# A change to a kernel

A Trainium2 kernel in raw Bass. Each change is traced through the code before it is run; then its result is given, and at the end why.

## The inputs

From the reference program:

~~~python
D_MODEL = 1024
BATCH = 1
SEQ = 512
DEPTH = 2
D_PLE = 256
D_LRU = 3 * D_MODEL // 4
D_RET = 3 * D_MODEL // 4
D_SGU = D_MODEL // 2
D_MIX = D_LRU + D_RET + D_SGU
LRU_BLOCKS = 8
LRU_BLOCK_DIM = D_LRU // LRU_BLOCKS
CONV_WIDTH = 4
LRU_C = 8.0
RET_HEADS = 6
RET_HEAD_DIM = D_RET // RET_HEADS
RET_CHUNK = 128
ROPE_BASE = 10000.0
SGU_GROUPS = 4
SGU_GROUP_DIM = D_SGU // SGU_GROUPS
SGU_CHUNK = 128
D_IN = 2 * D_LRU + 4 * D_RET + 3 * D_SGU
EPS = 1e-6
_first_inputs = first_inputs
_narrow_inputs = first_inputs
DEPTH_2 = 1
GRID_W = 64
CTX_LEN = 256
HEAD_DIM = 128
N_Q_HEADS = 4
N_KV_HEADS = 2
Q_PER_KV = N_Q_HEADS // N_KV_HEADS
ATTN_WIDTH = N_Q_HEADS * HEAD_DIM
KV_WIDTH = N_KV_HEADS * HEAD_DIM
AXIS_DIM = HEAD_DIM // 2
ROPE_THETA = 10000.0
Q_BLOCK = 128
CONV_WIDTH_2 = D_MODEL - ATTN_WIDTH
CONV_K = 3
MIX_WIDTH = ATTN_WIDTH + CONV_WIDTH_2
Q_END = ATTN_WIDTH
K_END = Q_END + KV_WIDTH
KV_END = K_END + KV_WIDTH
CB_END = KV_END + CONV_WIDTH_2
N_EXPERTS = 32
def setup_inputs(seed=0):
    out = dict(first_inputs(seed))
    for name, value in second_inputs(seed + 1).items():
        if name != "x":
            out[name + "_2"] = value
    return out
def setup_inputs(seed=0):
    import zlib
    import numpy as np
    out = dict(_drawn_inputs(seed))
    spreads = {}
    factors = {'lru_b_a': 4.919,
     'lru_b_x': 2.79,
     'g_norm2_2': 3.917,
     'g_q_2': 2.812,
     'b_router_2': 4.48,
     'b_gate_up_2': 6.141,
     'b_down_2': 22.208}
    for name, (base, spread) in spreads.items():
        noise = np.random.default_rng([zlib.crc32(name.encode()), seed]).standard_normal(out[name].shape)
        drawn = base * np.exp(spread * noise) if base else spread * noise
        out[name] = __import__('jax').numpy.asarray(drawn.astype(out[name].dtype))
    for name, factor in factors.items():
        out[name] = (out[name] * factor).astype(out[name].dtype)
    return out
~~~

## The kernel

This version passes the check below. Parts that the changes do not touch are left out, as marked.

~~~python
from contextlib import ExitStack
import numpy as np
import concourse.bass as bass
from concourse import mybir
F32 = mybir.dt.float32
F32R = mybir.dt.float32r
I32 = mybir.dt.int32
U32 = mybir.dt.uint32
ALU = mybir.AluOpType
ACT = mybir.ActivationFunctionType
AX = mybir.AxisListType
N_CONST = 6
# ... lines 13 to 15 left out
P = 128
S = 512
D = 1024
DK = D // P
ST = S // P
L = 2
LRU_T = 768 // P
LRU_BLOCK = 96
HEADS = 6
CONV = 4
SGU_G = 4
CTX = 256
QH, KVH = 4, 2
KEYS = S + CTX
KT = KEYS // P
E_N, TOP = 32, 4
DFF = 1024
LIMIT, ALPHA = 7.0, 1.702
BLOCKS = 48
LISTS = BLOCKS + 2
ACC_ROWS = S + P
UNIT = 4096
HALF = UNIT // 2
HALVES = 12
RAW, SPLIT = 6, 4
# ... lines 41 to 46 stand in the diff
    v, a, n = "V", "A", iter(range(1, 100))
    col = lambda pool, *names: [(g, True, pool, g) for g in names]
    def partial(name, count, last):
        return [(f"{name}.{q}", True, "part", next(n)) if q < count - 1 else (f"{name}.{q}", True, a, last)
                for q in range(count)]
    out = col(a, "xl0", "xl1", "xl2") + col(v, "gl0") + col(a, "xl3", "xl4", "xl5") + \
        col(v, *(f"gl{i}" for i in range(1, 6)))
    for g, count in ((0, 4), (1, 2)):
        out += [(f"lru{g}.{w}", False, a, f"i{3 * g + 2}") for w in range(2)]
        out += partial(f"v{g}", count, f"v{g}.{ST - 1}")
        out += col(v, *(f"gr{i}" for i in (range(2) if g == 0 else range(2, 6))))
    for h in range(HEADS):
        out += col(v, f"q{h}", f"k{h}")
    out += partial("vs", 4, f"vs{ST - 1}")
    out += col(v, *(f"gs{i}" for i in range(4)), *(f"u{i}" for i in range(4)))
    out += partial("wo", 16, f"w{DK - 1}")
    out += col(a, *(f"g{i}" for i in range(DK)))
    out += [(f"ple{i}", False, v, f"p{DK - 1}") for i in range(4)]
    return out, next(n) - 1
def tail_pieces():
# ... lines 67 to 136 left out
def build(nc, io):
    ctx = ExitStack()
    with ctx:
        def sb(name, shape, dt=F32):
            return ctx.enter_context(nc.sbuf_tensor(name, shape, dt))
        def sem(name):
            return ctx.enter_context(nc.semaphore(name))
        hT = sb("hT", [P, DK, S])
        ident = sb("ident", [P, P])
        ones = sb("ones", [P, P])
        before = sb("before", [P, P])
        cst = sb("cst", [P, C_END])
        brt = sb("router_bias", [P, E_N])
        cond = sb("cond", [P, DK, 2])
        tri = sb("tri", [P, P])
        par_all = sb("par_all", [P, L, NPAR])
        par = sb("par", [P, NPAR])
        par2 = sb("par2", [P, NPAR2])
        mv = sb("mv", [P, ST, 2])
        bn = sb("bn", [P, ST, 6])
        small = sb("small", [P, 64])
        ada = sb("ada", [P, 48, 2])
        coef = sb("coef", [P, 3, DK])
        list_tok = sb("slot_tokens", [P, LISTS], I32)
        list_gate = sb("slot_gates", [P, LISTS])
        lst = sb("lst", [P, 2, 2], I32)
        rows_i = sb("rows_i", [P, 2], I32)
        np_i = sb("np_i", [1, 1], I32)
        be_r = sb("be_r", [1, LISTS], I32)
        scr_size = 17700
        early = ExitStack()
        mix = early.enter_context(nc.sbuf_tensor("mix", [P, 16, S], F32))
        pieces = early.enter_context(nc.sbuf_tensor("pieces", [P, A_RAW, PIECE], F32))
        wps = early.enter_context(nc.sbuf_tensor("pieces_split", [P, A_SPLIT, 2, PIECE], F32R))
        ys = early.enter_context(nc.sbuf_tensor("y_split", [P, 2, DK, S], F32R))
        scr = early.enter_context(nc.sbuf_tensor("scr", [P, scr_size], F32))
        early.close()
        early = ExitStack()
        early.enter_context(nc.sbuf_tensor("tiles_0_3", [P, 4, S], F32))
        hcs = early.enter_context(nc.sbuf_tensor("context_split", [P, 2, DK, CTX], F32R))
# ... lines 177 to 188 stand in the diff
        xg, y_sb = xgy[:, 0:2, :], xgy[:, 2:4, :]
        b_raw = xgy[0:2 * E_N, 0:3, :].rearrange("p a b -> p (a b)")
        place = h_sb[:].rearrange("p (s k q) -> p s k q", s=2, k=TOP)
        flat = act_buf[:].rearrange("p a b -> p (a b)")
        owner = flat[:, 0:2 * TOP * 3 * LISTS].rearrange("p (s k c b) -> p s k c b", s=2, k=TOP, c=3)
        reached = flat[:, 2 * TOP * 3 * LISTS:2 * TOP * 3 * LISTS + TOP * (LISTS + 1)].rearrange("p (k b) -> p k b", k=TOP)
        at_ = 2 * TOP * 3 * LISTS + TOP * (LISTS + 1)
        first_past, rem = flat[:, at_:at_ + TOP], flat[:, at_ + TOP:at_ + 2 * TOP]
        empty = flat[:, at_ + 2 * TOP:at_ + 2 * TOP + LISTS]
        glu, thb, lin = (act_buf[:, i, :] for i in range(3))
        ps = ctx.enter_context(nc.psum_tensor("ps", [P, 8, 512], F32))
        def carve(at, *dims):
            n = int(np.prod(dims))
            assert at[0] + n <= scr_size, at
            v = scr[:, at[0]:at[0] + n]
            at[0] += n
            if len(dims) == 2:
                v = v.rearrange("p (a b) -> p a b", a=dims[0])
            return v
# ... lines 208 to 254 left out
        h2n = carve(at, ST, D)
        assert at[0] <= 6 * D
        h2_dram = nc.dram_tensor("h2_rows", [S, D], F32, kind="Internal").ap()
        acc_dram = nc.dram_tensor("acc_rows", [ACC_ROWS, D], F32, kind="Internal").ap()
# ... lines 259 to 362 left out
        ATT_SCALE = float(P) ** -0.5
        SH1, SC1, GT1, SH2, SC2, GT2 = range(0, 48, 8)
        def tail_sp(sp):
            for t in range(A_RAW, len(TAIL)):
                sp.wait_ge(*piece_done(L, t - A_RAW, tail=True))
                sp.dma_start(pieces[:, t % A_RAW, :], io["pieces"][L * NP + t]).then_inc(p_in[t % A_RAW], 16)
            bias_sp(sp)
            for t in range(ST):
                sp.wait_ge(h2n_ready, t + 1)
                sp.dma_start(h2_dram[t * P:(t + 1) * P, :], h2n[:, t, :]).then_inc(h2_out, 16)
            experts_sp(sp)
        def tail_pe(pe, mm):
# ... lines 375 to 387 left out
            def features(pool, g, name, rows, cols=S):
# ... lines 389 to 392 left out
                for k in range(DK):
                    for a, b in PRODUCTS:
                        m = mm(out, w[:, a, k, :], rows[:, b, k, :], k == 0 and a + b == 0, k == DK - 1 and a == 1)
                m.then_inc(pool.full, 1)
            def by_token(g, rows, t):
                pe.wait_ge(BA.free, BA.reusable(0, g))
                for k in range(DK):
                    w = wps[:, T_AT[f"v{k // 4}"] % A_SPLIT].rearrange("p c (k n) -> p c k n", k=4)
                    for a, b in PRODUCTS:
                        m = mm(ps[:, BA.bank(g), 0:256], rows[:, b, k, t * P:(t + 1) * P], w[:, a, k % 4, :],
                               k == 0 and a + b == 0, k == DK - 1 and a == 1)
                m.then_inc(BA.full, 1)
            def group(pool, g, pairs, out=None, cols=S):
                pe.wait_ge(pool.free, pool.reusable(0, g))
                out = ps[:, pool.bank(g), 0:cols] if out is None else out
                for j, (a, b) in enumerate(pairs):
                    m = mm(out, a, b, j == 0, j == len(pairs) - 1)
                m.then_inc(pool.full, 1)
            def sums(pool, g, first, n, free_n=True, cols=S):
                pe.wait_ge(pool.free, pool.reusable(0, g))
                for k in range(n):
                    pe.wait_ge(sq2_ready, first + k + 1)
                    m = mm(ps[:, pool.bank(g), 0:cols], ones[:], sq2[:, (first + k) % 2, 0:cols], k == 0, k == n - 1)
# ... lines 416 to 421 left out
            def modulation(j):
                g = f"ar{j}"
                pe.wait_ge(BA.free, BA.reusable(0, g))
                for c in range(4):
                    w = direct(f"ada{j}.{c}")
                    for k in range(DK):
                        m = mm(ps[0:2, BA.bank(g), c * P:(c + 1) * P], cond[:, k, :], w[:, k, :], k == 0, k == DK - 1)
# ... lines 429 to 473 left out
            def scores(n):
# ... lines 475 to 478 left out
                mm(ps[:, b, :], q, kTa[:, h // 2, 0:S], True, True)
                mm(ps[:, b + 1, 0:CTX], q, kTa[:, h // 2, S:KEYS], True, True).then_inc(sc_full, 1)
# ... lines 481 to 492 left out
            for n in range(QH * ST):
# ... lines 494 to 496 left out
                if n % ST == ST - 1:
                    h = n // ST
                    pe.wait_ge(pt_ready, n + 1)
                    for j in range(KT):
                        m = mm(ps[:, 5, :], vall[:, j, (h // 2) * P:(h // 2 + 1) * P], eT[:, j, :], j == 0, j == KT - 1)
# ... lines 502 to 512 left out
            for t in range(ST):
                for k in range(DK):
                    m = mm(ps[:, CV.bank(g), t * E_N:(t + 1) * E_N], h2T[:, k, t * P:(t + 1) * P], w[:, k, :],
# ... lines 516 to 527 left out
            for t in range(ST + 1):
                for t2 in range(min(t + 1, ST)):
                    lhs = before[:] if t2 == t else ones[:]
                    m = mm(ps[:, CV.bank(g), t * E_N:(t + 1) * E_N], lhs, chosen[:, t2, :], t2 == 0, t2 == min(t, ST - 1))
# ... lines 532 to 534 left out
            for t in range(ST):
                pe.wait_ge(onehot_ready, t + 1)
                for k in range(TOP):
                    m = mm(ps[:, CV.bank(g), 0:3 * LISTS], place[:, t % 2, k, :],
                           owner[:, t % 2, k].rearrange("p c b -> p (c b)"), t + k == 0, t + k == ST + TOP - 2)
                m.then_inc(onehot_used if t < ST - 1 else CV.full, 1)
            experts_pe(pe, mm)
        def tail_act(act, squares, root):
            sk = dict(rd=sq2_ready, fr=sq2_free)
            def copy(out, pool, g, cols=S):
                act.wait_ge(pool.full, pool.done(0, g))
                nc.scalar.activation(out, ps[:, pool.bank(g), 0:cols], ACT.Copy).then_inc(pool.free, 1)
# ... lines 547 to 549 left out
            def rows(j):
# ... lines 551 to 553 left out
                nc.scalar.activation(arow[:, j % 2, :], ps[0:2, BA.bank(f"ar{j}"), :], ACT.Copy).then_inc(arow_ready, 1)
                act.drain().then_inc(BA.free, 1)
            ahead_of = Ahead(A_SPLIT)
            def ahead(n):
                for i in ahead_of.up_to(n + A_SPLIT, len(T_SPLIT)):
                    act.wait_ge(*last_use(0, TAIL[T_SPLIT[i - A_SPLIT]]))
                    act.wait_ge(*landed(L, T_SPLIT[i]))
                    nc.scalar.activation(wps[:, i % A_SPLIT, 0], pieces[:, T_SPLIT[i] % A_RAW, :],
                                         ACT.Copy).then_inc(p_high, 1)
            def mixed_high(k):
                nc.scalar.activation(ys[:, 0, k, :], mix[:, 8 + k, :], ACT.Copy).then_inc(mixh, 1)
            root(A, "next", L - 1, 0, D, std2, ready=std2_ready, free=std2_free, per=0)
            act.drain().then_inc(A.free, 1)
            for i in range(1, A_SPLIT):
                act.wait_ge(*landed(L, i))
                nc.scalar.activation(wps[:, i, 0], pieces[:, i % A_RAW, :], ACT.Copy).then_inc(p_high, 1)
# ... lines 570 to 573 left out
            root2(BA, "cnorm", 1, D, cols=CTX)
            squares(DK, DK, lambda k: hT[:, k, :], f_ready, lambda k: k + 1, sq2, free_at=DK - 2, **sk)
            root2(BA, "xnorm", 2, D)
# ... lines 577 to 624 left out
            for n in range(QH * ST):
# ... lines 626 to 630 left out
                nc.scalar.activation(prob[:, n % 2, :], s_, ACT.Exp, bias=small[:, c:c + 1],
                                     scale=ATT_SCALE, accum_out=small[:, c + 3:c + 4]).then_inc(exp_ready, 1)
# ... lines 633 to 642 left out
            root2(CA, "norm2", 11, D)
# ... lines 644 to 654 left out
        def turned_copy(act, n):
# ... lines 656 to 658 left out
            nc.scalar.activation(eT[:, :, t * P:(t + 1) * P], src, ACT.Copy).then_inc(pt_ready, 1)
        def tail_dve(dve, inverse, rope):
# ... lines 661 to 690 left out
            for k in range(DK):
                dve.wait_ge(ch_ready, k + 1)
                nc.vector.scalar_tensor_tensor(hcs[:, 1, k, :], ctxT[:, k, :], ada[:, SH1 + k, 1:2],
                                               hcs[:, 0, k, :].bitcast(F32), ALU.add, ALU.subtract).then_inc(cmm_ready, 1)
            def shifted_low(k):
                dve.wait_ge(y2h_ready, k + 1)
                nc.vector.scalar_tensor_tensor(ys[:, 1, k, :], tmp2[:, k % 4, :], ada[:, SH1 + k, 0:1],
                                               ys[:, 0, k, :].bitcast(F32), ALU.add, ALU.subtract).then_inc(y2_ready, 1)
# ... lines 699 to 783 left out
            for t in range(ST):
                nc.vector.max_index(ix8[:, t, :].bitcast(U32), mx8[:, t, :], logits[:, t, :])
                nc.vector.tensor_scalar(gates[:, t, :], mx8[:, t, 0:TOP], mx8[:, t, 0:1], None, ALU.subtract)
# ... lines 787 to 810 left out
            nc.vector.tensor_tensor(pbase, pend, nblk, ALU.subtract)
# ... lines 812 to 831 left out
            dve.sem_inc(low, 2)
# ... lines 833 to 847 left out
            for t in range(ST):
                slot, own = slotf[:, t * TOP:(t + 1) * TOP], owner[:, t % 2]
                wide = lambda v: v.unsqueeze(2).to_broadcast([P, TOP, LISTS])
                nc.vector.tensor_tensor(reached, edges, slot.unsqueeze(2).to_broadcast([P, TOP, LISTS + 1]), ALU.is_le)
# ... lines 852 to 854 left out
                nc.vector.reduce_sum(first_past, reached, AX.X)
                nc.vector.tensor_tensor(own[:, :, 0, :], reached[:, :, 0:LISTS], reached[:, :, 1:LISTS + 1], ALU.subtract)
                dve.drain()
                nc.vector.scalar_tensor_tensor(rem, first_past, -float(P), slot, ALU.mult, ALU.add)
                nc.vector.tensor_tensor(own[:, :, 1, :], own[:, :, 0, :], wide(token[:, t, :]), ALU.mult)
                nc.vector.tensor_tensor(own[:, :, 2, :], own[:, :, 0, :], wide(gates[:, t, :]), ALU.mult)
                dve.drain()
                nc.vector.tensor_tensor(place[:, t % 2], cst[:, C_NEG:C_TOKEN].unsqueeze(1).to_broadcast([P, TOP, P]),
                                        rem.unsqueeze(2).to_broadcast([P, TOP, P]), ALU.is_equal)
                dve.drain().then_inc(onehot_ready, 1)
            x = full(CV, "lists")[:, 0:3 * LISTS].rearrange("p (c b) -> p c b", c=3)
            nc.vector.tensor_scalar(empty, x[:, 0, :], -1.0, 1.0, ALU.mult, ALU.add)
            nc.vector.tensor_copy(list_gate[:], x[:, 2, :])
            dve.drain()
            nc.vector.scalar_tensor_tensor(list_tok[:], empty, q_(par2, "dump"), x[:, 1, :], ALU.mult, ALU.add)
            dve.drain().then_inc(list_ready, 1)
            dve.sem_inc(CV.free, 1)
            experts_dve(dve)
        raw_in = [sem(f"half_in{j}") for j in range(RAW)]
# ... lines 874 to 879 stand in the diff
        glu_ready, th2_ready, act_ready = sem("glu_ready"), sem("tanh_ready"), sem("act_ready")
        ye_ready, scattered = sem("ye_ready"), sem("scattered")
# ... lines 882 to 887 stand in the diff
        def raw_landed(b, p):
            at_ = FIRST + p
            before_ = sum(1 for m in (0, 1) if m % RAW == at_ % RAW and m < at_)
            before_ += sum(1 for m in range(FIRST, at_) if m % RAW == at_ % RAW)
            return raw_in[at_ % RAW], 16 * (2 * b + before_ + 1)
        def bias_sp(sp):
            sp.wait_ge(CV.full, CV.done(0, "w7"))
            for i in range(2):
                sp.dma_start(b_raw[i * E_N:(i + 1) * E_N, :], io["b_moe"]).then_inc(bias_in, 16)
        def bias_act(act):
            act.wait_ge(bias_in, 32)
            nc.scalar.activation(b_split[0:2 * E_N, :], b_raw, ACT.Copy).then_inc(bias_high, 1)
        def bias_pool(pool):
            pool.drain()
            nc.gpsimd.memset(b_split[2 * E_N:P, :].bitcast(F32), 0.0)
            pool.drain()
            pool.wait_ge(bias_high, 1)
            nc.gpsimd.tensor_tensor(b_split[E_N:2 * E_N, :], b_raw[E_N:2 * E_N, :],
                                    b_split[E_N:2 * E_N, :].bitcast(F32), ALU.subtract).then_inc(bias_split, 1)
            pool.drain()
            nc.gpsimd.memset(xgy[:], 0.0)
            pool.drain()
        def experts_sp(sp):
            sp.wait_ge(be_ready, 1)
            n = block_pairs(sp)
            sp.wait_ge(CV.full, CV.done(0, "pos"))
            sp.wait_ge(CA.full, CA.n)
            def expert(b):
                return sp.value_load(be_r[0:1, bass.ds(b, 1)], min_val=0, max_val=E_N - 1)
            def load(e, n_, j, q):
                sp.dma_start(raw[:, n_ % RAW, :].unsqueeze(1),
                             io["w_moe"][bass.ds(6 * e + j, 1), :, q * HALF:(q + 1) * HALF]
                             .rearrange("a p n -> p a n")).then_inc(raw_in[n_ % RAW], 16)
            e = expert(0)
            for q in range(2):
                load(e, q, 0, q)
            with sp.Fori(0, n) as i:
                for s in range(2):
# ... lines 926 to 932 stand in the diff
            n = block_pairs(pe)
            pe.wait_ge(CA.free, CA.n + len(CA.banks))
            pe.wait_ge(CV.free, CV.n + len(CV.banks))
            def turn(src, bank):
                for j in range(4):
                    m = pe.transpose(ps[:, bank, j * P:(j + 1) * P], src[:, j * P:(j + 1) * P], ident[:])
                return m
            def turn_rows(s):
                turn(xg[:, s, 0:S], 6)
                turn(xg[:, s, S:D], 7).then_inc(t_full, 1)
            def bias(j, s):
                mm(ps[:, j, :], sel[:, s, :], b_split[:, j * S:(j + 1) * S], True, False)
            def half(n_, slot, j, q, s, inc=1):
                rows = xgT[:, s] if j < 4 else hTe[:]
                w = wsp[:, slot % SPLIT]
                pe.wait_ge(high, n_ + 1)
                for k in range(4):
                    at_ = (4 * q + k) * P
                    for part in range(2):
                        mm(ps[:, j, :], rows[:, part, at_:at_ + P], w[:, 0, k * S:(k + 1) * S], False, False)
                pe.wait_ge(low, n_ + 3)
                for k in range(4):
                    at_ = (4 * q + k) * P
# ... lines 956 to 961 stand in the diff
            pe.wait_ge(sel_ready, 1)
            bias(0, 0)
            pe.wait_ge(t_out, 1)
            half(0, 0, 0, 0, 0)
            half(1, 1, 0, 1, 0, inc=3)
            with pe.Fori(0, n) as i:
                for s in range(2):
# ... lines 969 to 975 stand in the diff
                    pe.wait_ge(xg_in[1 - s], 16 * (i + s) + 16)
                    turn_rows(1 - s)
                    run(1)
                    bias(2, s)
                    run(2)
                    run(3)
# ... lines 982 to 994 stand in the diff
                    bias(0, 1 - s)
                    run(8)
# ... lines 997 to 1012 stand in the diff
                nc.scalar.activation(dst, src, ACT.Copy, scale=scale).then_inc(t_high, 1)
            def take_out(s):
                nc.scalar.activation(y_sb[:, s, :], ps[:, 4:6, :].rearrange("p a b -> p (a b)"), ACT.Copy,
                                     scale=lst[:, s, 1:2].bitcast(F32)).then_inc(ye_ready, 1)
            act.wait_ge(CA.full, CA.n)
            act.wait_ge(CV.full, CV.done(0, "pos"))
            for p in range(2):
                high_part(p, p, (raw_in[p], 16))
            turned_high(xgT[:, 0, 0, :], 6, 2, 1)
# ... lines 1022 to 1036 stand in the diff
                        if p == 5:
                            turned_high(xgT[:, 1 - s, 0, :], 6, 2, 3 * b + 2)
# ... lines 1039 to 1055 stand in the diff
                nc.vector.scalar_tensor_tensor(dst, src, scale, high_.bitcast(F32), ALU.mult,
                                               ALU.subtract).then_inc(t_out, 1)
            def select(b, s):
                nc.vector.tensor_scalar(sel[:, s, :], be_bc[:, bass.ds(b, 1)].to_broadcast([P, P]),
                                        q_(par2, "part32"), None, ALU.is_equal).then_inc(sel_ready, 1)
            def clipped_gate(b, at_):
                dve.wait_ge(used, half_at(b, -3 if at_ == 0 else 3) + 1)
                nc.vector.tensor_scalar(glu, ps[:, 2 * at_, :], LIMIT, None, ALU.min).then_inc(glu_ready, 1)
            def hidden_rows(b, at_):
                dve.wait_ge(used, half_at(b, 1 if at_ == 0 else 5) + 1)
                nc.vector.tensor_scalar(lin, ps[:, 2 * at_ + 1, :], LIMIT, -LIMIT, ALU.min, ALU.max)
                dve.wait_ge(th2_ready, 2 * b + at_ + 1)
                nc.vector.scalar_tensor_tensor(glu, thb, 1.0, glu, ALU.add, ALU.mult)
                dve.drain()
                nc.vector.scalar_tensor_tensor(h_sb[:, at_ * S:(at_ + 1) * S], lin, 1.0, glu, ALU.add,
                                               ALU.mult).then_inc(act_ready, 1)
                dve.drain()
            dve.sem_inc(act_ready, 2)
# ... lines 1074 to 1085 stand in the diff
                            select(b + 1, 1 - s)
# ... lines 1087 to 1101 stand in the diff
            pool.wait_ge(h2_out, 16 * ST)
            pool.wait_ge(acc_init, 16 * (ACC_ROWS // P))
            pool.wait_ge(list_ready, 1)
            def fetch(b, s):
                nc.gpsimd.tensor_copy(rows_i[:, s:s + 1], list_tok[:, bass.ds(b, 1)])
                pool.drain()
                nc.gpsimd.indirect_dma_start(out=xg[:, s, :], out_offset=None, in_=h2_dram[:, :],
                                             in_offset=bass.IndirectOffsetOnAxis(ap=rows_i[:, s:s + 1].bitcast(U32), axis=0),
                                             bounds_check=S - 1, oob_is_err=False).then_inc(xg_in[s], 16)
            def take_list(b, s):
                nc.gpsimd.tensor_copy(lst[:, s, 0:1], list_tok[:, bass.ds(b, 1)])
                nc.gpsimd.tensor_copy(lst[:, s, 1:2].bitcast(F32), list_gate[:, bass.ds(b, 1)])
                pool.drain()
                pool.sem_inc(lst_ready, 1)
            def add_rows(s, at):
                pool.wait_ge(ye_ready, at)
                pool.sem_inc(pool_turns, 1)
                nc.gpsimd.indirect_dma_start(out=acc_dram[:, :],
                                             out_offset=bass.IndirectOffsetOnAxis(ap=lst[:, s, 0:1].bitcast(U32), axis=0),
                                             in_=y_sb[:, s, :], in_offset=None, compute_op=ALU.add).then_inc(scattered, 16)
            fetch(0, 0)
            fetch(1, 1)
            take_list(BLOCKS, 1)
            take_list(0, 0)
            with pool.Fori(0, n) as i:
                for s in range(2):
                    b = 2 * i + s
                    pool.wait_ge(t_full, 3 * b + 1)
                    pool.sem_inc(pool_turns, 1)
                    fetch(b + 2, s)
                    add_rows(1 - s, b + 1)
                    pool.wait_ge(scattered, 16 * b + 16)
                    pool.sem_inc(pool_turns, 1)
                    take_list(b + 1, 1 - s)
            add_rows(1, 2 * n + 1)
            pool.wait_ge(scattered, 32 * n + 16)
            for s in range(2):
                pool.wait_ge(xg_in[s], 16 * n + 16)
            pool.sem_inc(z_ready, 1)
# ... lines 1141 to 1147 stand in the diff
                sp.wait_ge(fin_ready, DK + k + 1)
                sp.dma_start(io["out"][k * P:(k + 1) * P, :], hT[:, k, :]).then_inc(out_done, 16)
            sp.wait_ge(out_done, 16 * DK)
        def final_pe(pe, mm):
            pe.wait_ge(acc_in, 16 * ST)
            pe.wait_ge(z_ready, 1)
            for k in range(DK):
                g = f"t{k}"
                pe.wait_ge(DV.free, DV.reusable(0, g))
                for t in range(ST):
                    m = pe.transpose(ps[:, DV.bank(g), t * P:(t + 1) * P], accn[:, t, k * P:(k + 1) * P], ident[:])
                m.then_inc(DV.full, 1)
            for k in range(DK):
                pe.wait_ge(sq3_ready, k + 1)
                m = mm(ps[:, 6, :], ones[:], xg_flat[:, k * S:(k + 1) * S], k == 0, k == DK - 1)
            m.then_inc(sq3_ready, 1)
        def final_act(act):
            act.drain()
            for k in range(DK):
                act.wait_ge(fin_ready, k + 1)
                nc.scalar.activation(xg_flat[:, k * S:(k + 1) * S], hT[:, k, :], ACT.Square).then_inc(sq3_ready, 1)
            act.wait_ge(sq3_ready, DK + 1)
            nc.scalar.activation(glu, ps[:, 6, :], ACT.Sqrt, bias=EPSC, scale=1.0 / D).then_inc(std3_ready, 1)
# ... lines 1171 to 1187 left out
        def _(sp):
            for kt in range(DK):
                sp.dma_start(hT[:, kt, :], io["xT"][kt * P:(kt + 1) * P, :]).then_inc(x_in, 16)
            for n in range(A_RAW):
                sp.dma_start(pieces[:, n, :], io["pieces"][n]).then_inc(p_in[n], 16)
            with sp.Fori(0, L) as layer:
                for n in range(NP):
                    if n == L_SPLIT[L_AT["q0"]]:
                        sp.wait_ge(h_ready, (2 * layer + 1) * DK)
                        one = bass.ds(layer, 1)
                        sp.dma_start(lngb[:, 0:1, :], io["ln_g"][one].partition_broadcast(P)).then_inc(sgu_in, 16)
                        sp.dma_start(lngb[:, 1:2, :], io["ln_b"][one].partition_broadcast(P)).then_inc(sgu_in, 16)
                        sp.dma_start(bsb.unsqueeze(1), io["b_s"][one].partition_broadcast(P)).then_inc(sgu_in, 16)
                        sp.dma_start(wsT.unsqueeze(1), io["wsT"][one].rearrange("a p g n -> p a g n")).then_inc(sgu_in, 16)
                    sp.wait_ge(*piece_done(layer, n))
                    sp.dma_start(pieces[:, n % A_RAW, :].unsqueeze(1),
                                 io["pieces"][bass.ds(layer * NP + (n + A_RAW), 1)]
                                 .rearrange("a p n -> p a n")).then_inc(p_in[n % A_RAW], 16)
            tail_sp(sp)
        @block.tensor
        def _(pe):
            pe.wait_ge(const_in, 16 * N_CONST)
            def mm(out, lhsT, rhs, start, stop):
                return pe.matmul(out, lhsT, rhs, start=start, stop=stop)
            def norm_sums(pool, g, layer, first, n, ready, free, buf, cols=S, per=NSQ):
                pe.wait_ge(pool.free, pool.reusable(layer, g))
                for k in range(n):
                    pe.wait_ge(ready, layer * per + first + k + 1)
                    m = mm(ps[:, pool.bank(g), 0:cols], ones[:], buf[:, (first + k) % 2, 0:cols], k == 0, k == n - 1)
# ... lines 1217 to 1219 left out
            def next_sum(layer, k):
                pe.wait_ge(sq_ready, layer * NSQ + NSQ + k + 1)
                m = mm(ps[:, A.bank("next"), :], ones[:], sq[:, k % 2, :], k == 0, k == DK - 1)
# ... lines 1223 to 1228 left out
            with pe.Fori(0, L) as layer:
# ... lines 1230 to 1234 left out
                def project(pool, g, first=None):
# ... lines 1236 to 1239 left out
                    for k in range(DK):
                        if first is not None:
                            pe.wait_ge(yl_pool if k % 2 else y_ready, layer * DK + first // 2 + k // 2 + 1)
                        for b in range(2):
                            mm(out, w[:, 0, k, :], ys[:, b, k, :], k == 0 and b == 0, False)
                    low_of(n)
                    for k in range(DK):
                        m = mm(out, w[:, 1, k, :], ys[:, 0, k, :], False, k == DK - 1)
                    m.then_inc(pool.full, 1)
                def natural(name, piece, count, cols):
                    per = DK // count
                    for q in range(count):
                        n = L_AT[f"{piece}.{q}"]
                        w = high_of(n).rearrange("p c (k n) -> p c k n", k=per)
                        for t in range(ST):
                            if q == 0:
                                pe.wait_ge(A.free, A.reusable(layer, name(t)))
                            for k in range(per):
                                for b in range(2):
                                    mm(ps[:, A.bank(name(t)), 0:cols], ys[:, b, q * per + k, t * P:(t + 1) * P],
                                       w[:, 0, k, :], q + k + b == 0, False)
                        low_of(n)
                        for t in range(ST):
                            for k in range(per):
                                m = mm(ps[:, A.bank(name(t)), 0:cols], ys[:, 0, q * per + k, t * P:(t + 1) * P],
# ... lines 1265 to 1275 left out
                for g in range(2):
                    pe.wait_ge(xc_ready, layer * 6 + 3 * g + 3)
                    wbd = [direct(f"lru{g}.{wi}")[:, 0:7 * P].rearrange("p (n m) -> p n m", n=7) for wi in range(2)]
                    for m in range(3):
                        ks = [(n, k) for n, (k, mm_) in enumerate(PAIRS) if mm_ == m]
                        for wi, wn in enumerate(("r", "i")):
                            name = f"{wn}{3 * g + m}"
                            pe.wait_ge(A.free, A.reusable(layer, name))
                            for j, (n, k) in enumerate(ks):
                                x = mm(ps[:, A.bank(name), :], wbd[wi][:, n, :], xc[:, 3 * g + k, :],
# ... lines 1286 to 1292 left out
                def scores(g):
                    pe.wait_ge(qk_ready, layer * HEADS + g + 1)
                    for c in (0, 1, 3, 2):
# ... lines 1296 to 1298 left out
                        x = mm(ps[:, V.bank(name), first:first + S - c * P],
# ... lines 1300 to 1302 left out
                for h in range(HEADS + 1):
# ... lines 1304 to 1317 left out
                    for c in range(ST):
# ... lines 1319 to 1321 left out
                        x = mm(ps[:, V.bank(f"o{g}"), c * P:S], vnat[:, c, g * P:(g + 1) * P],
# ... lines 1323 to 1332 left out
                for g in range(SGU_G):
                    name = f"mx{g}"
                    pe.wait_ge(V.free, V.reusable(layer, name))
                    for c in range(ST):
                        x = mm(ps[:, V.bank(name), c * P:(c + 1) * P], vs[:, c, g * P:(g + 1) * P],
# ... lines 1338 to 1340 left out
                for k in range(16):
# ... lines 1342 to 1346 left out
                    for m, (pool, g) in enumerate(w_of):
                        if k == 0:
                            pe.wait_ge(pool.free, pool.reusable(layer, g))
                        for b in range(2):
                            mm(ps[:, pool.bank(g), :], w[:, 0, m * P:(m + 1) * P], ys[:, b, k % DK, :],
                               k == 0 and b == 0, False)
                        if k == 15:
                            mm(ps[:, pool.bank(g), :], w[:, 1, m * P:(m + 1) * P], ys[:, 0, k % DK, :],
                               False, True).then_inc(pool.full, 1)
                    if k < 15:
                        low_of(n)
                        for m, (pool, g) in enumerate(w_of):
                            x = mm(ps[:, pool.bank(g), :], w[:, 1, m * P:(m + 1) * P], ys[:, 0, k % DK, :], False, False)
# ... lines 1360 to 1365 left out
                for m in range(DK):
                    g = f"p{m}"
                    pe.wait_ge(V.free, V.reusable(layer, g))
                    for k in range(2):
                        x = mm(ps[:, V.bank(g), :], wp[k][:, m * P:(m + 1) * P], pT[k][:, 0:S], k == 0, k == 1)
# ... lines 1371 to 1377 left out
            tail_pe(pe, mm)
        @block.scalar
        def _(act):
# ... lines 1381 to 1388 left out
            nc.scalar.activation(cond[:], q_(par2, "cond", 0, 2 * DK).rearrange("p (k c) -> p k c", k=DK), ACT.Tanh,
                                 scale=0.5).then_inc(prep_a, 1)
# ... lines 1391 to 1399 left out
            def root(pool, g, layer, i, width, out, cols=S, ready=None, free=None, per=NSTD):
                act.wait_ge(pool.full, pool.done(layer, g))
                act.wait_ge(free or std_free, layer * per + i + 1)
                nc.scalar.activation(out[:, i % 2, 0:cols], ps[:, pool.bank(g), 0:cols], ACT.Sqrt,
                                     bias=EPSC, scale=1.0 / width).then_inc(ready or std_ready, 1)
            squares(0, DK, lambda k: hT[:, k, :], h_ready, lambda k: k + 1, sq)
            act.wait_ge(*landed(0, 0))
            nc.scalar.activation(wps[:, 0, 0], pieces[:, 0, :], ACT.Copy).then_inc(p_high, 1)
            with act.Fori(0, L) as layer:
                ahead_of = Ahead(A_SPLIT)
                def ahead(name):
                    for n in ahead_of.up_to(L_AT[name] + A_SPLIT, NS + A_SPLIT):
# ... lines 1412 to 1414 left out
                        nc.scalar.activation(wps[:, n % A_SPLIT, 0], pieces[:, at_ % A_RAW, :],
                                             ACT.Copy).then_inc(p_high, 1)
                def normalised_high(first):
                    for k in range(DK):
                        act.wait_ge(yn_ready, layer * 2 * DK + first + k + 1)
                        nc.scalar.activation(ys[:, 0, k, :], tmp[:, k % 4, :], ACT.Copy).then_inc(yh_ready, 1)
# ... lines 1421 to 1426 left out
                nc.scalar.activation(std[:, 0, :], ps[:, A.bank("next"), :], ACT.Sqrt, bias=EPSC,
                                     scale=1.0 / D).then_inc(std_ready, 1)
                act.drain().then_inc(A.free, 1)
                for n in range(1, A_SPLIT):
                    act.wait_ge(*landed(layer, n))
                    nc.scalar.activation(wps[:, n, 0], pieces[:, n % A_RAW, :], ACT.Copy).then_inc(p_high, 1)
                normalised_high(0)
                def gate(g, tile, i):
                    nc.scalar.activation(mix[:, tile, :], full(V, g), ACT.Tanh, scale=0.5).then_inc(th_ready, 1)
                for u in range(2):
                    for j in range(3):
# ... lines 1438 to 1441 left out
                        nc.scalar.activation(xl[:, i % 2, 4:4 + S], x, ACT.Copy).then_inc(xl_ready, 1)
# ... lines 1443 to 1449 left out
                for g in range(2):
                    if g == 1:
                        act.wait_ge(lru_done, layer * 6 + 3)
                    for m in range(3):
                        i = 3 * g + m
                        nc.scalar.activation(mix[:, 9 + m, :], full(A, f"r{i}"), ACT.Tanh, scale=0.5,
                                             bias=par[:, PC["b_a"] + i:PC["b_a"] + i + 1]).then_inc(A.free, 1)
                        nc.scalar.activation(tmp[:, m, :], full(A, f"i{i}"), ACT.Tanh, scale=0.5,
# ... lines 1458 to 1465 left out
                    for t in range(ST):
                        cols = 512 if g == 0 else 256
                        nc.scalar.activation(vnat[:, t, 512 * g:512 * g + cols], full(A, f"v{g}.{t}")[:, 0:cols],
                                             ACT.Copy).then_inc(A.free, 1)
# ... lines 1470 to 1495 left out
                for t in range(ST):
                    x = full(A, f"vs{t}")
                    nc.scalar.activation(vs[:, t, :], x, ACT.Copy).then_inc(A.free, 1)
# ... lines 1499 to 1506 left out
                for k in range(16):
# ... lines 1508 to 1516 left out
                    nc.scalar.activation(ys[:, 0, k % DK, :], mix[:, k, :], ACT.Copy).then_inc(mixh, 1)
# ... lines 1518 to 1520 left out
                root(A, "norm2", layer, 7, D, std)
# ... lines 1522 to 1524 left out
                for m in range(DK):
                    ahead(f"g{min(m, 4)}")
                    nc.scalar.activation(mix[:, m, :], full(A, f"g{m}"), ACT.Tanh, scale=0.5).then_inc(A.free, 1)
# ... lines 1528 to 1532 left out
        def _(dve):
# ... lines 1534 to 1551 left out
            nc.vector.tensor_tensor(prep_c, prep_e, prep_c, ALU.subtract)
# ... lines 1553 to 1611 left out
            def normalised(gain, r, base, half_base):
                def low(k):
                    dve.wait_ge(yh_ready, base + k + 1)
                    nc.vector.tensor_tensor(ys[:, 1, k, :], tmp[:, k % 4, :], ys[:, 0, k, :].bitcast(F32),
                                            ALU.subtract).then_inc(y_ready, 1)
                for k in range(DK):
# ... lines 1618 to 1621 left out
                    if k >= 1 and k % 2:
                        low(k - 1)
                        dve.drain()
                dve.drain().then_inc(std_free, 1)
            with dve.Fori(0, L) as layer:
# ... lines 1627 to 1736 left out
                for t in range(ST):
                    nc.vector.tensor_scalar(vs[:, t, :], vs[:, t, :], mv[:, t, 0:1], small[:, 4 + t:5 + t],
                                            ALU.subtract, ALU.mult)
# ... lines 1740 to 1775 left out
        def _(pool):
# ... lines 1777 to 1782 left out
            def low_part_of(count, n, at_):
                pool.wait_ge(p_high, count)
                nc.gpsimd.tensor_tensor(wps[:, n % A_SPLIT, 1], pieces[:, at_ % A_RAW, :],
                                        wps[:, n % A_SPLIT, 0].bitcast(F32), ALU.subtract).then_inc(p_low, 1)
            def mixed_low(count, k, tile):
                pool.wait_ge(mixh, count)
                nc.gpsimd.tensor_tensor(ys[:, 1, k, :], mix[:, tile, :], ys[:, 0, k, :].bitcast(F32),
                                        ALU.subtract).then_inc(mixl, 1)
            for n in range(A_SPLIT):
                low_part_of(n + 1, n, n)
            with pool.Fori(0, L) as layer:
                def odd_lows(first):
                    for k in range(1, DK, 2):
                        pool.wait_ge(yh_ready, layer * 2 * DK + first + k + 1)
                        nc.gpsimd.tensor_tensor(ys[:, 1, k, :], tmp[:, k % 4, :], ys[:, 0, k, :].bitcast(F32),
                                                ALU.subtract).then_inc(yl_pool, 1)
# ... lines 1799 to 1819 left out
def constants():
# ... lines 1821 to 1827 left out
    half = np.arange(64, dtype=f)
    inv = (f(10000.0) ** (-half / f(64))).astype(f)
# ... lines 1830 to 1836 left out
    return {
# ... lines 1838 to 1843 left out
        "zeros": np.zeros((P, D), f),
# ... lines 1845 to 1851 left out
def layout(x):
# ... lines 1853 to 1900 left out
    for half in range(2):
        for part in range(2):
            w_moe[:, 2 * half + part] = gu[:, :, :, part, half].transpose(0, 2, 1, 3)
        w_moe[:, 4 + half] = dn[:, :, :, half].transpose(0, 2, 1, 3)
# ... lines 1905 to 1924 left out
def kernel(**inputs):
    import concourse.bacc as bacc
    from concourse.bass_utils import run_bass_kernel_spmd as run
# ... lines 1928 to 1931 left out
    io["out"] = nc.dram_tensor("out_T", (D, S), F32, kind="ExternalOutput").ap()
    build(nc, io)
    r = run(nc, [arrays], core_ids=[0])
    return np.ascontiguousarray(np.asarray(r.results[0]["out_T"]).T).reshape(1, S, D)
~~~

## The check

Each version is built for the chip and then run in the instruction-level simulator with its race detector on. The run must end, and the outputs must be finite and agree with the reference within bounds. A version can fail by a data race, a semaphore race, a deadlock, NaN or inf, wrong values, a read of memory that it has not written, or a refusal by the build. The simulator fills memory that was never written with NaN and refuses most reads of bytes that still belong to an earlier tile. The race detector takes semaphore waits and drains, with what follows from them, as order. Queue order serves between TensorE's matmuls and transposes, except in the row-tile case below; on another engine it does not order a compute instruction's write after an earlier compute instruction's read, whatever the distance. It also counts as data races, when nothing orders them, two engines on one PSUM bank and 32-partition quadrant, reads included; two matmuls from different row tiles of one tiling mode into one bank and quadrant; and two Pool instructions in which different Q7 cores both read or both write the same 16 partitions, the cores being counted from each operand's start partition. A wait on an engine's compute instruction covers its earlier compute instructions. Most reads of SBUF or PSUM bytes last written under another tensor's name are refused, padding included.

## Change 1, to the kernel above

~~~diff
--- before.py
+++ after.py
@@ -41,6 +41,7 @@
 TURN = [(1, 0, 0), (1, 1, 0), (2, 0, 0), (2, 1, 0), (3, 0, 0), (3, 1, 0),
         (4, 0, 0), (5, 0, 0), (0, 0, 1), (0, 1, 1), (4, 1, 0), (5, 1, 0)]
 FIRST = 4
+SPLITS = 10
 PIECE = UNIT // 4
 A_RAW, A_SPLIT = 5, 4
 def layer_pieces():
@@ -177,12 +178,13 @@
         early.close()
         raw = sb("raw", [P, RAW, HALF])
         wsp = sb("w_split", [P, SPLIT, 2, HALF], F32R)
-        hTe = sb("hidden_T", [P, 2, D], F32R)
+        hTe = sb("hidden_T", [P, 2, S], F32R)
         xgT = sb("rows_T", [P, 2, 2, D], F32R)
-        sb("routing_end", [P, D])
+        sb("routing_end", [P, 2 * D])
         xgy = sb("rows", [P, 4, D])
         h_sb = sb("hidden", [P, D])
         act_buf = sb("act_buf", [P, 3, S])
+        hTw = sb("hidden_T_whole", [P, S])
         b_split = sb("bias_split", [P, 3 * D], F32R)
         sel = sb("expert_rows", [P, 2, P], F32R)
         be_bc = sb("block_experts", [P, LISTS])
@@ -874,6 +876,7 @@
         bias_in, bias_high, bias_split = (sem(n) for n in ("bias_in", "bias_high", "bias_split"))
         lst_ready, xg_in = sem("slots_ready"), [sem(f"rows_in{s}") for s in range(2)]
         high, low = sem("high_ready"), sem("low_ready")
+        whole_ready = sem("hidden_whole")
         used = sem("half_used")
         t_full, t_high, t_out = sem("t_full"), sem("t_high"), sem("t_out")
         sel_ready = sem("sel_ready")
@@ -882,6 +885,7 @@
         acc_in, fin_ready, out_done, z_ready = sem("acc_in"), sem("fin_ready"), sem("out_done"), sem("z_ready")
         sq3_ready, std3_ready = sem("sq3_ready"), sem("std3_ready")
         half_at = lambda b, p: HALVES * b + FIRST + p
+        split_at = lambda b, p: SPLITS * b + 2 + p
         def block_pairs(eng):
             eng.wait_ge(np_ready, 1)
             return eng.value_load(np_i[0:1, 0:1], min_val=1, max_val=BLOCKS // 2)
@@ -926,7 +930,10 @@
                     b = 2 * i + s
                     e, e_next = expert(b), expert(b + 1)
                     for p, (j, q, after) in enumerate(TURN):
-                        sp.wait_ge(low, half_at(b, p) - RAW + 3)
+                        if p in (4, 5):
+                            sp.wait_ge(used, half_at(b, p) - RAW + 1)
+                        else:
+                            sp.wait_ge(low, SPLITS * b + p + 1 if p < RAW else split_at(b, p - RAW) + 3)
                         load(e_next if after else e, FIRST + p, j, q)
             final_sp(sp, n)
         def experts_pe(pe, mm):
@@ -956,6 +963,12 @@
                     m = mm(ps[:, j, :], rows[:, 0, at_:at_ + P], w[:, 1, k * S:(k + 1) * S], False,
                            q == 1 and k == 3)
                 m.then_inc(used, inc)
+            def whole(b, p, j):
+                w = raw[:, (FIRST + p) % RAW, :]
+                pe.wait_ge(*raw_landed(b, p))
+                for k in range(4):
+                    m = mm(ps[:, j, :], hTw[:, k * P:(k + 1) * P], w[:, k * S:(k + 1) * S], False, k == 3)
+                m.then_inc(used, 1)
             pe.wait_ge(bias_split, 1)
             pe.wait_ge(xg_in[0], 16)
             turn_rows(0)
@@ -969,7 +982,7 @@
                     b = 2 * i + s
                     def run(p):
                         j, q, after = TURN[p]
-                        half(half_at(b, p), FIRST + p, j, q, (s + after) % 2)
+                        half(split_at(b, p), SPLITS * s + 2 + p, j, q, (s + after) % 2)
                     pe.wait_ge(act_ready, 2 * b + 2)
                     bias(1, s)
                     run(0)
@@ -982,13 +995,13 @@
                     bias(3, s)
                     run(4)
                     pe.wait_ge(act_ready, 2 * b + 3)
-                    pe.wait_ge(t_out, 3 * b + 2)
+                    pe.wait_ge(t_out, 2 * b + 2)
                     turn(h_sb[:, 0:S], 6).then_inc(t_full, 1)
                     run(5)
                     pe.wait_ge(ye_ready, b + 1)
                     bias(4, s)
                     bias(5, s)
-                    pe.wait_ge(t_out, 3 * b + 3)
+                    pe.wait_ge(t_out, 2 * b + 3)
                     run(6)
                     run(7)
                     pe.wait_ge(sel_ready, b + 2)
@@ -997,16 +1010,15 @@
                     pe.wait_ge(act_ready, 2 * b + 4)
                     turn(h_sb[:, S:D], 7).then_inc(t_full, 1)
                     run(9)
-                    pe.wait_ge(t_out, 3 * b + 4)
-                    run(10)
-                    run(11)
+                    pe.wait_ge(whole_ready, b + 1)
+                    whole(b, 10, 4)
+                    whole(b, 11, 5)
             final_pe(pe, mm)
         def experts_act(act):
             n = block_pairs(act)
-            def high_part(n_, p, landed_):
+            def high_part(slot, p, landed_):
                 act.wait_ge(*landed_)
-                nc.scalar.activation(wsp[:, p % SPLIT, 0], raw[:, p % RAW, :], ACT.Copy).then_inc(
-                    high, 3 if p == 1 else 1)
+                nc.scalar.activation(wsp[:, slot % SPLIT, 0], raw[:, p % RAW, :], ACT.Copy).then_inc(high, 1)
             def turned_high(dst, bank, wide, at, scale=1.0):
                 act.wait_ge(t_full, at)
                 src = ps[:, bank:bank + wide, :].rearrange("p a b -> p (a b)")
@@ -1022,15 +1034,15 @@
             with act.Fori(0, n) as i:
                 for s in range(2):
                     b = 2 * i + s
-                    for p in range(HALVES):
+                    for p in range(SPLITS):
                         if p == 8:
-                            turned_high(hTe[:, 0, 0:S], 6, 1, 3 * b + 3, 0.5)
-                        act.wait_ge(used, half_at(b, p) - SPLIT + 1)
-                        high_part(half_at(b, p), FIRST + p, raw_landed(b, p))
+                            turned_high(hTe[:, 0, :], 6, 1, 3 * b + 3, 0.5)
+                        act.wait_ge(used, half_at(b, p - SPLIT) + 1 if p >= SPLIT else HALVES * b + 1 + p // 3)
+                        high_part(SPLITS * s + 2 + p, FIRST + p, raw_landed(b, p))
                         if p == 1:
                             act.wait_ge(glu_ready, 2 * b + 1)
                             nc.scalar.activation(thb, glu, ACT.Tanh, scale=ALPHA / 2).then_inc(th2_ready, 1)
-                        if p == 3:
+                        if p == 4:
                             act.wait_ge(lst_ready, b + 1)
                             act.wait_ge(used, HALVES * b + FIRST)
                             take_out(1 - s)
@@ -1039,17 +1051,19 @@
                         if p == 7:
                             act.wait_ge(glu_ready, 2 * b + 2)
                             nc.scalar.activation(thb, glu, ACT.Tanh, scale=ALPHA / 2).then_inc(th2_ready, 1)
-                    turned_high(hTe[:, 0, S:D], 7, 1, 3 * b + 4, 0.5)
+                    act.wait_ge(t_full, 3 * b + 4)
+                    nc.scalar.activation(hTw[:], ps[:, 7, :], ACT.Copy, scale=0.5).then_inc(whole_ready, 1)
             act.wait_ge(lst_ready, 2 * n + 1)
             act.wait_ge(used, HALVES * 2 * n + FIRST)
             take_out(1)
             final_act(act)
         def experts_dve(dve):
             n = block_pairs(dve)
-            def low_part(n_, p):
+            def low_part(n_, slot, p):
                 dve.wait_ge(high, n_ + 1)
-                nc.vector.tensor_tensor(wsp[:, p % SPLIT, 1], raw[:, p % RAW, :], wsp[:, p % SPLIT, 0].bitcast(F32),
-                                        ALU.subtract).then_inc(low, 3 if p == 1 else 1)
+                w = wsp[:, slot % SPLIT]
+                nc.vector.tensor_tensor(w[:, 1], raw[:, p % RAW, :], w[:, 0].bitcast(F32),
+                                        ALU.subtract).then_inc(low, 1)
             def turned_low(dst, high_, bank, wide, at, scale=1.0):
                 dve.wait_ge(t_high, at)
                 src = ps[:, bank:bank + wide, :].rearrange("p a b -> p (a b)")
@@ -1074,12 +1088,12 @@
             nc.vector.memset(ps[:, 4:6, :], 0.0)
             select(0, 0)
             for p in range(2):
-                low_part(p, p)
+                low_part(p, p, p)
             turned_low(xgT[:, 0, 1, :], xgT[:, 0, 0, :], 6, 2, 1)
             with dve.Fori(0, n) as i:
                 for s in range(2):
                     b = 2 * i + s
-                    for p in range(HALVES):
+                    for p in range(SPLITS):
                         if p == 1:
                             clipped_gate(b, 0)
                         if p == 3:
@@ -1087,15 +1101,14 @@
                         if p == 5:
                             hidden_rows(b, 0)
                         if p == 6:
-                            turned_low(xgT[:, 1 - s, 1, :], xgT[:, 1 - s, 0, :], 6, 2, 3 * b + 2)
+                            turned_low(xgT[:, 1 - s, 1, :], xgT[:, 1 - s, 0, :], 6, 2, 2 * b + 2)
                         if p == 7:
                             clipped_gate(b, 1)
                         if p == 8:
-                            turned_low(hTe[:, 1, 0:S], hTe[:, 0, 0:S], 6, 1, 3 * b + 3, 0.5)
+                            turned_low(hTe[:, 1, :], hTe[:, 0, :], 6, 1, 2 * b + 3, 0.5)
                         if p == 9:
                             hidden_rows(b, 1)
-                        low_part(half_at(b, p), FIRST + p)
-                    turned_low(hTe[:, 1, S:D], hTe[:, 0, S:D], 7, 1, 3 * b + 4, 0.5)
+                        low_part(split_at(b, p), SPLITS * s + 2 + p, FIRST + p)
             final_dve(dve, n)
         def experts_pool(pool):
             n = block_pairs(pool)
@@ -1141,7 +1154,7 @@
         accn = mix[:, 0:DK, :].rearrange("p a b -> p (a b)").rearrange("p (t n) -> p t n", t=ST)
         def final_sp(sp, n):
             sp.wait_ge(z_ready, 1)
-            sp.wait_ge(low, HALVES * 2 * n + FIRST + 2)
+            sp.wait_ge(low, SPLITS * 2 * n + 4)
             for t in range(ST):
                 sp.dma_start(accn[:, t, :], acc_dram[t * P:(t + 1) * P, :]).then_inc(acc_in, 16)
             for k in range(DK):
~~~

### Trace

1. The diff, in order:
   - `SPLITS = 10`.
   - `hTe` halves to `[P, 2, S]`, `routing_end` doubles, and `hTw [P, S]` F32 is new ahead of `b_split`, `sel`, `be_bc`.
   - Semaphore `whole_ready` and numbering `split_at` are new.
   - SP waits on `used` for p 4 and 5 and on renumbered `low` elsewhere.
   - PE gets `whole` for halves 10 and 11 (banks 4, 5).
   - `run` takes split numbers; `t_out` waits go from 3 to 2 per block.
   - ACT: `high` by 1, new `used` waits, take_out at p 4, bank 7 copied to `hTw`.
   - DVE: ten low parts, renumbered `t_high`, last `turned_low` removed.
   - `final_sp` waits for `SPLITS * 2 * n + 4`.

2. Addresses, in bytes from the base of `mix`.
   - Early set: mix 32768, pieces to 53248, wps to 86016, ys to 118784, scr to 189584.
   - Late set: raw 0–49152, wsp to 114688, hTe to 118784, xgT to 135168, routing_end to 143360, xgy to 159744, h_sb to 163840, act_buf to 169984, hTw to 172032, b_split to 184320, sel to 185344, be_bc to 185544.
   - The late set still ends under scr's 189584, so the total does not grow, and `xgy` stays at scr float 6144, matching `assert at[0] <= 6 * D`.

3. Is anything live under the moved tensors?
   - `xgT` now covers scr's first 16384 bytes. Its first write, `turned_high(xgT[:, 0, 0, :], 6, 2, 1)`, follows `t_full`, which follows `xg_in[0]`, whose fetch follows `h2_out` and `list_ready`. The h2n stores and the DVE routing are therefore over.
   - `b_split`, `sel` and `be_bc` rise 2048 bytes inside scr. The carves at those floats (13312 to 16690) are in lines left out, as is the place of the `bias_pool` call. `bias_sp` waits for `w7`. This stays open as a residual risk.

4. Counts of `high` and `low`.
   - The two first halves give high 2. `dve.sem_inc(low, 2)` plus two low parts gives low 4.
   - `half(0)` needs high 1, low 3; `half(1)` needs 2 and 4.
   - Block b, half p has split index 10b+2+p, after which high is 10b+3+p and low is 10b+5+p, as `n_ + 1` and `n_ + 3` ask.
   - The end value is 20n+4, exactly what `final_sp` waits for. accn covers 16384 bytes, raw slots 0 and 1, last read by the low parts of p 8 and 9. PE's `whole` reads slots 2 and 3, which lie outside it.

5. Raw slots, (4+p) % 6: does any load overwrite an unread half?
   - p 0..3 of block b replace p 6..9 of b-1, whose low values are 10b+1..10b+4. The wait `SPLITS * b + p + 1` gives those values. In block 0, p 2 and 3 need low 3 and 4, the two first halves.
   - p 4, 5 replace p 10, 11, which only PE reads. `used` after half 10 of b-1 is 12(b-1)+4+11 = 12b+3, and the wait is 12b+8-6+1 = 12b+3. p 5 gives 12b+4. In block 0 the values 3 and 4 are met by `half(1, ..., inc=3)`, which leaves 4.
   - p 6..11 wait for the low of p-6; p 10 and 11 thus follow p 4 and 5.
   - `raw_landed(b, 10)`: slot 2 has loads 8 and 14 per block, so the value is 16(2b+2). The p 4 load had landed before ACT's read, and the next one waits for PE, so no other increment can meet this wait.

6. wsp slots: `SPLITS * s + 2 + p` modulo 4; two blocks are 20, a multiple of 4.
   - For p ≥ 4 ACT waits for half p-4.
   - For p 0..3 the earlier users are halves 6..9 of b-1, with used 12b-1, 12b, 12b+1, 12b+2. The waits `HALVES * b + 1 + p // 3` are 12b+1, 12b+1, 12b+1, 12b+2, never too small. At b 0, p 3 asks 2 for slot 1 and gets 4.
   - The DVE's write of part 1 follows ACT's `high`, so it inherits this order.

7. Turn counters.
   - `t_full` keeps three per block: 3b+2, 3b+3, 3b+4.
   - `t_high` and `t_out` now start at 1 and gain two: 2b+2 for the rows, 2b+3 for hTe. Every changed wait uses these.
   - Bank 7 is rewritten by `turn(h_sb[:, S:D], 7)` after `t_out` 2b+2, so both row readers are done. The next `turn_rows` follows `pe.wait_ge(whole_ready, b + 1)`, so ACT's copy is done. Bank 6 is covered by 2b+3.

8. `whole` itself.
   - Half 10 is (4, 1, 0) and half 11 (5, 1, 0); their rows are features 512–1023, exactly bank 7's `h_sb[:, S:D]` turned and scaled by 0.5.
   - Operands are F32 SBUF, [128,128] and [128,512], into one bank. `start=False` continues the group opened by `bias(4)`/`bias(5)` and halves 6 and 7; stop comes at k 3. F32 products elsewhere in this kernel use the same `mm`. The Trainium skill's PSUM page states that a matmul without first_mm adds where the bit is set, which the bias left set over the bank.
   - Rewriting `hTw` in block b follows ACT's wait at p 4 for `HALVES * b + FIRST` = 12b+4, after half 11 of b-1.
   - hTe is now read only with q 0, indices 0–511, within S.

9. Could take_out at p 4, or the removed DVE wait, open a race or cycle?
   - take_out reads banks 4 and 5 after used 12b+4, so after both `whole` calls. PE's `bias(4, s)` waits for `ye_ready` b+1, and ACT reaches p 4 needing only half 0.
   - Without the last `turned_low`, DVE's `clipped_gate(b, 0)` still waits for used 12b+2. `h_sb[:, S:D]` is rewritten only after half 5 of the next block, past the PE turn.
   - `whole` needs ACT past p 9, hence `t_full` 3b+4, hence `act_ready` 2b+4 from DVE's p 9, which needs half 5 and the tanh at ACT p 7. Each lies earlier on its queue. ACT's p 8 needs `t_full` 3b+3, issued before run(5). SP issues halves 10 and 11 before waiting on the next block's `used`. No cycle forms.

10. Weighing: slots, counters, banks and values agree at the first, middle and last block. The riskiest new access is the SP load over the raw slots that PE reads directly, closed by `sp.wait_ge(used, half_at(b, p) - RAW + 1)`. What remains is the 2048-byte shift of `b_split` over unprinted carves, which would show as a race or a wrong-name read. The forecast is a pass.

Verdict before the run: it passes the check (chance of passing: 82 in 100).

### Result

The version passed the check. It also gave the right result on a Trainium2 chip.

## Why change 1 passed

A near version failed with a data race:

~~~text
RaceCondition: Single-core race (core 0)
WRITE(scr) without proper synchronization with prior op READ(rows) which is Pool instruction #249, but this WRITE is only synchronized with Pool instructions through #247.
Prior Instruction I-10362 :  PL TensorTensor wait:S[bias_high]>=1 out=[dt.float32r@bias_split_set+98304:[[3072, 32], [1, 3072]]] in=[dt.float32@rows_set+131072:[[4096, 32], [1, 3072]], dt.float32@bias_split_set+98304:[[3072, 32], [1, 3072]]] op=AluOpType.subtract  update:S[bias_split]++1
[cut]
~~~

From that version to this one:

~~~diff
--- before.py
+++ after.py
@@ -180,10 +180,10 @@
         wsp = sb("w_split", [P, SPLIT, 2, HALF], F32R)
         hTe = sb("hidden_T", [P, 2, S], F32R)
-        hTw = sb("hidden_T_whole", [P, S])
         xgT = sb("rows_T", [P, 2, 2, D], F32R)
-        sb("routing_end", [P, D])
+        sb("routing_end", [P, 2 * D])
         xgy = sb("rows", [P, 4, D])
         h_sb = sb("hidden", [P, D])
         act_buf = sb("act_buf", [P, 3, S])
+        hTw = sb("hidden_T_whole", [P, S])
         b_split = sb("bias_split", [P, 3 * D], F32R)
         sel = sb("expert_rows", [P, 2, P], F32R)
~~~

The place most easily broken is where `xgy` lies over the routing scratch `scr`. `scr` starts 118784 bytes from the base of `mix`. The carves up to `h2n` may use its first 6 * D = 6144 floats, by `assert at[0] <= 6 * D`, so they may reach byte 143360.

In this version `hTe` shrinks by 4096 bytes and `sb("routing_end", [P, 2 * D])` gives them back. `xgy` therefore starts at 143360, as before the change, and `hTw` stands after `act_buf`.

In the near version `hTw` (2048 bytes) stood before `xgT` and `routing_end` was `[P, D]`, so `xgy` started at 141312, 2048 bytes below the end that the assert allows to the carves. `bias_pool` reads `b_raw`, a view of `xgy`, and the message names that read: Pool #249, the subtract that updates `bias_split`, reading `rows`. The write is to `scr` and is ordered with Pool only through #247. Its instruction is cut; likely it is a write of the last 512 floats allowed to the carves up to `h2n`.

The deciding rule is the checker's, as the message shows: a write needs order after another engine's earlier read of the same bytes. The code supplies none between that `scr` write and the Pool read, and the placement makes none necessary. The version's correct result on the chip is a separate run; no chip run of the near version is shown.

The trace in hindsight. The forecast was right. Step 2 decided it: `xgy` "stays at scr float 6144" recounts to (143360 - 118784) / 4 = 6144, the place the near version lost. Step 10 still named the SP load over the raw slots as riskiest.

Step 9 is false in "ACT reaches p 4 needing only half 0": before that take_out ACT also waits for raw landings, for `glu_ready` 2b+1 at p 1 and for `lst_ready` b+1. Those waits close too, so the conclusion stands.

Step 3's open doubt, the 2048-byte rise of `b_split`, `sel` and `be_bc` over carves in lines left out, is settled for the simulator by this pass. The place of the `bias_pool` call also rested on left-out lines.

To carry over. When a tensor in a hand-laid address stack is resized or added, recompute in bytes the start of each later tensor that is touched early, and compare it with the end of the older scratch still being written there.
